# A change to a kernel

A Trainium2 kernel in raw Bass. Each change is traced through the code before it is run; then its result is given, and at the end why.

## The inputs

From the reference program:

~~~python
D_MODEL = 1024
BATCH = 1
SEQ = 512
DEPTH = 2
N_CONV_LAYERS = DEPTH // 2
N_ATTN_LAYERS = DEPTH - N_CONV_LAYERS
CONV_WIDTH = 3
HEAD_DIM = 64
N_HEADS = D_MODEL // HEAD_DIM
BRANCHES = ((128, 1), (512, 4), (2048, 16))
N_BRANCHES = len(BRANCHES)
Q_WIDTH = N_BRANCHES * N_HEADS * HEAD_DIM
D_FF = -(-8 * D_MODEL // (3 * 256)) * 256
ROPE_THETA = 10000.0
RMS_EPS = 1e-6
NEG_INF = -1e30
DEPTH_2 = 1
D_MIX = D_MODEL
N_Q_HEADS = 8
N_KV_HEADS = 2
Q_PER_KV = N_Q_HEADS // N_KV_HEADS
D_ATTN = N_Q_HEADS * HEAD_DIM
D_CONV = D_MIX - D_ATTN
CONV_WIDTH_2 = 31
WINDOW = 128
BLOCK = 128
N_BUCKETS = 32
MAX_EXACT = N_BUCKETS // 2
MAX_DISTANCE = 128
D_FF_2 = int(math.ceil(8 * D_MODEL / 3 / 256) * 256)
EPS = 1e-6
D_Q = N_Q_HEADS * HEAD_DIM
D_KV = N_KV_HEADS * HEAD_DIM
D_IN = D_Q + 2 * D_KV + 2 * D_CONV
_drawn_inputs = setup_inputs
def setup_inputs(seed=0):
    out = dict(first_inputs(seed))
    for name, value in second_inputs(seed + 1).items():
        if name != "x":
            out[name + "_2"] = value
    return out
def setup_inputs(seed=0):
    import zlib
    import numpy as np
    out = dict(_drawn_inputs(seed))
    spreads = {}
    factors = {'ffn_post_g_2': 3.055, 'conv_dw_b_2': 3.68, 'conv_ln_b_2': 7.568, 'attn_sinks_2': 8.0}
    for name, (base, spread) in spreads.items():
        noise = np.random.default_rng([zlib.crc32(name.encode()), seed]).standard_normal(out[name].shape)
        drawn = base * np.exp(spread * noise) if base else spread * noise
        out[name] = __import__('jax').numpy.asarray(drawn.astype(out[name].dtype))
    for name, factor in factors.items():
        out[name] = (out[name] * factor).astype(out[name].dtype)
    return out
~~~

## The kernel

This version passes the check below. Parts that the changes do not touch are left out, as marked.

~~~python
import itertools
import math
from contextlib import ExitStack
import numpy as np
import concourse.bass as bass
from concourse import mybir
F32 = mybir.dt.float32
F32R = mybir.dt.float32r
BF16 = mybir.dt.bfloat16
I32 = mybir.dt.int32
ACT = mybir.ActivationFunctionType
ALU = mybir.AluOpType
AX = mybir.AxisListType
P = 128
S = 512
D = 1024
KC = D // P
D_FF = 2816
FC = D_FF // P
# ... lines 20 to 26 left out
CB = C2 // P
PE_BLOCK = CB - 1
PE_TAPS = [16, 15]
# ... lines 30 to 36 stand in the diff
CONV_OUT = CONV_IN + 12
FFN_A = CONV_OUT + 4
DOWN_A = FFN_A + FC
QKV = DOWN_A + FC // 2
ATT_OUT = QKV + 4 * GROUP
FFN_B = ATT_OUT + 4
DOWN_B = FFN_B + FC
IN2 = DOWN_B + FC // 2
DIAG2 = IN2 + 7
OUT2A = DIAG2 + 2
PW2 = OUT2A + 2
OUT2B = PW2 + 1
FFN_C = OUT2B + 2
DOWN_C = FFN_C + FC
UNITS = DOWN_C + FC // 2
# ... lines 52 to 57 left out
G_MIX_PRE, G_MIX_POST, G_FFN_PRE, G_FFN_POST = 0, 16, 32, 48
# ... lines 59 to 65 left out
LNG = CDB + CB
# ... lines 67 to 69 left out
POST_GAIN = [None, G_MIX_POST, G_FFN_POST, G_MIX_POST + KC, G_FFN_POST + KC, G2_MIX_POST, G2_FFN_POST]
LAST_ROWS = [None, FFN_A - 1, QKV - 1, FFN_B - 1, IN2 - 1, FFN_C - 1, UNITS - 1]
KEPT = [(), (1, 2, 3), (1, 2, 3), (), (1, 2, 3), (), (1, 2, 3, 4, 5, 6, 7)]
# ... lines 73 to 78 stand in the diff
    return 3 if u - 2 in LAST_ROWS[1:] else u % 2
PI_CLAMP = 3.1415925
TWO_PI_1, TWO_PI_2, TWO_PI_3 = 6.28125, 1.9350051879882812e-3, 3.0199159819567528e-7
class SelfOrder:
    def __init__(self, eng, sem):
        self.eng, self.sem, self.n, self.i, self.per = eng, sem, 0, None, 0
    def mark(self, ins):
        ins.then_inc(self.sem, 1)
        self.n += 1
# ... lines 88 to 90 left out
    def wait(self, back=0):
        self.eng.wait_ge(self.sem, self.value(back))
# ... lines 93 to 129 left out
def program(nc, x_t, pos, w_all, par, par2, masks, ident_c, zr_c, rel, onehot, skew, out_t):
    ctx = ExitStack()
    with ctx:
        cursor = [-(-nc.sbuf_base // 32) * 32]
        def sb(name, shape, dt=F32, at=None):
            size = int(np.prod(shape[1:])) * (2 if dt == BF16 else 4)
            if at is None:
                at = cursor[0]
                cursor[0] += -(-size // 32) * 32
            assert at + size <= nc.sbuf_usable_end, (name, at + size)
            return nc.alloc_sbuf_tensor_at(name, shape, dt, offset=at)
# ... lines 141 to 147 left out
        x_hi = sb("x_hi", [P, KC, S], F32R)
        x_lo = sb("x_lo", [P, KC, S], F32R)
        part = sb("part", [P, KC, S], at=x_hi_at)
        region = cursor[0]
# ... lines 152 to 157 left out
        K16 = KC * S * 4
# ... lines 159 to 176 left out
        u2 = sb("u2", [P, CB, S + 32], at=u2_at)
        c2_at = u2_at + CB * (S + 32) * 4
# ... lines 179 to 184 stand in the diff
        cos_t = sb("cos_t", [P, S])
        sin_t = sb("sin_t", [P, S])
        par_s = sb("par_s", [P, PCOLS])
        mask_b = sb("mask_b", [P, 3 * P], BF16)
        ident = sb("ident", [P, P])
        ident_b = sb("ident_b", [P, P], BF16)
        zr = sb("zr", [P, P + 3])
        ones = sb("ones", [P, P])
        eps_t = sb("eps_t", [P, 1])
        r_col = sb("r_col", [P, 8])
        st = sb("st", [P, 96])
        ACC, TMP, RQ = 0, 3, 5
# ... lines 197 to 209 left out
        PADDED = TAPS2 - 1 + S
        u_hi = sb("u_hi", [P, PADDED], F32R, at=region + K16 + 4 * S * 4)
        u_lo = sb("u_lo", [P, PADDED], F32R, at=region + 2 * K16 + 4 * S * 4)
# ... lines 213 to 219 left out
        bank = [ctx.enter_context(nc.psum_tensor(f"bank{i}", [P, S], F32)) for i in range(8)]
        w_landed = [sem(f"w_landed{p}") for p in range(2)]
        w_rounded = sem("w_rounded")
        w_split = sem("w_split")
        unit_done = sem("unit_done")
# ... lines 225 to 238 left out
        ysq_done = sem("ysq_done")
        yacc_done = sem("yacc_done")
        ystat_done = sem("ystat_done")
        yr_ready = sem("yr_ready")
        h_ready = sem("h_ready")
        xhi_done = sem("xhi_done")
        x_ready = sem("x_ready")
        xsq_done = sem("xsq_done")
        xacc_done = sem("xacc_done")
        xstat_done = sem("xstat_done")
        xr_ready = sem("xr_ready")
        mixf_ready = sem("mixf_ready")
        mixhi_done = sem("mixhi_done")
        mix_ready = sem("mix_ready")
# ... lines 253 to 258 left out
        rcol_ps = sem("rcol_ps")
        rcol_ready = sem("rcol_ready")
# ... lines 261 to 288 left out
        conv_ready = sem("conv_ready")
        gated = sem("gated")
        uhi_done = sem("uhi_done")
        ulo_done = sem("ulo_done")
        pe_conv_taken = sem("pe_conv_taken")
# ... lines 294 to 297 left out
        part_done = sem("part_done")
        part_saved = sem("part_saved")
# ... lines 300 to 302 left out
        ln_sum = sem("ln_sum")
# ... lines 304 to 326 left out
        def gain(col):
            return par_s[:, col:col + 1]
# ... lines 329 to 337 left out
        def _(sp):
# ... lines 339 to 348 left out
            sp.dma_start(onehot_s[0:33, :], onehot).then_inc(tables_loaded, 16)
            sp.dma_start(pos_i[:], pos.to_broadcast([P, S])).then_inc(tables_loaded, 16)
            with sp.Fori(1, UNITS // 2) as i:
                for p in range(2):
                    sp.wait_ge(w_split, 2 * i + (p - 1))
                    sp.dma_start(w_raw[p][:], w_all[2 * i + p]).then_inc(w_landed[p], 16)
# ... lines 355 to 361 stand in the diff
        def _(pool):
            pool.memset(ones[:], 1.0).then_inc(consts_ready, 1)
# ... lines 364 to 376 left out
        def _(act):
            order = SelfOrder(act, act_order)
            def round_unit(u, i=None, per=0):
                p = u % 2
# ... lines 381 to 387 stand in the diff
                round_parts(u, parts_of(u), True)
            def round_parts(u, parts, last):
                for part, g in parts:
                    ins = nc.scalar.activation(w_hi[slot(u)][:, part], w_raw[u % 2][:, part], ACT.Copy,
                                               scale=1.0 if g is None else g)
# ... lines 393 to 399 left out
            def rstd(stat, out, width, ready):
                order.link(nc.scalar.activation(out, stat, ACT.Ln, bias=eps_t[:], scale=1.0 / width))
                nc.scalar.activation(out, out, ACT.Exp, scale=-0.5).then_inc(ready, 1)
            def post_norm(t):
                for i, m in enumerate(Y_ORDER[t]):
                    if m not in KEPT[t]:
                        act.wait_ge(y_copied, copied_count(t, i))
                    elif i < KC - 1:
                        act.wait_ge(y_done, 7 * (t - 1) + i + 1)
                    else:
                        act.wait_ge(unit_done, LAST_ROWS[t] + 1)
                    if i >= 3:
                        act.wait_ge(yacc_done, 6 * (t - 1) + i - 2)
                    dst = work[:, ACC if i == 0 else 1 + i % 2, :]
                    nc.scalar.activation(dst, bank[m][:] if m in KEPT[t] else y[:, m, :],
# ... lines 415 to 438 stand in the diff
                    act.wait_ge(evac, run(i, 4, ev + l + 1))
                    for m in range(2):
                        nc.scalar.activation(work[:, 2 + m, :], work[:, m, :], ACT.Silu).then_inc(silu_done, 1)
                    if not first:
                        round_unit(u0 + l + 2, i, 4)
                    for m in range(2):
# ... lines 445 to 451 stand in the diff
                    pair(2, i)
# ... lines 453 to 463 left out
            for n in range(PIECES):
                act.wait_ge(first_landed[n], 16 * 3)
                for p in range(2):
                    ins = nc.scalar.activation(w_hi[p][:, piece(n)], w_raw[p][:, piece(n)], ACT.Copy)
                    if n == PIECES - 1:
                        ins.then_inc(w_rounded, 1)
# ... lines 470 to 476 stand in the diff
                    for n, dst in enumerate((sin_t, cos_t)):
                        act.wait_ge(angle_ready, n + 1)
                        nc.scalar.activation(dst[:], (work[:, 4, :], work[:, 5, :])[n], ACT.Sin).then_inc(trig_done, 1)
# ... lines 480 to 498 left out
            def attend(group, pair, name):
# ... lines 500 to 512 left out
                elif name == "V3":
                    for a in range(2):
# ... lines 515 to 519 left out
                        nc.scalar.activation(ln_l[o_rows, a, :], ln_l[o_rows, a, :], ACT.Exp,
                                             scale=-1.0).then_inc(at_rl, 1)
            def move_qk(group):
                act.wait_ge(rope_done, 6 * group + 6)
                for half in range(2):
                    for j in range(4):
# ... lines 526 to 532 stand in the diff
                u0 = QKV + GROUP * g
                round_unit(u0)
# ... lines 535 to 581 left out
            for l in range(7):
                if l in (1, 3):
# ... lines 584 to 590 stand in the diff
                    nc.scalar.activation(u_hi[:], u2[:, PE_BLOCK, 0:PADDED],
                                         ACT.Copy).then_inc(uhi_done, 1)
# ... lines 593 to 607 left out
            for t in range(4):
# ... lines 609 to 617 left out
                for n in range(4):
                    if n % 2 == 0:
                        act.wait_ge(b_trans, 2 * t + n // 2 + 1)
                    dst = pt2[:, n, :].rearrange("p (h k) -> p h k", h=2)[:, :, lo:256]
                    nc.scalar.activation(dst, bank[4 + n % 2][:].rearrange("p (h k) -> p h k", h=2)[:, :, lo:256],
                                         ACT.Copy).then_inc(b_ptcopy, 1)
                if t < 3:
                    exponentials(t + 1)
# ... lines 626 to 648 stand in the diff
            for b in range(CB):
                act.wait_ge(ln_scaled, b + 1)
                nc.scalar.activation(c2[:, b, :], c2[:, b, :], ACT.Silu, bias=par2_s[:, LNB + b:LNB + b + 1],
                                     scale=par2_s[:, LNG + b:LNG + b + 1]).then_inc(z_done, 1)
# ... lines 653 to 659 stand in the diff
            for m in range(4):
                if m < 3:
                    act.wait_ge(pw_done, m + 1)
                else:
                    act.wait_ge(unit_done, PW2 + 1)
# ... lines 665 to 674 left out
        def _(dve):
            order = SelfOrder(dve, dve_order)
            v = nc.vector
            def rest_unit(u, i=None, per=0):
                p = u % 2
                dve.wait_ge(w_rounded, run(i, per, u + 1))
                rest_parts(u, parts_of(u), True)
# ... lines 682 to 685 left out
            def rest_parts(u, parts, last):
                p = slot(u)
                for part, g in parts:
                    hi, raw = w_hi[p][:, part].bitcast(F32), w_raw[u % 2][:, part]
                    if g is None:
                        ins = v.tensor_tensor(w_lo[p][:, part], raw, hi, ALU.subtract)
                    else:
                        ins = v.scalar_tensor_tensor(w_lo[p][:, part], raw, g, hi, ALU.mult, ALU.subtract)
# ... lines 694 to 700 stand in the diff
                else:
# ... lines 702 to 714 stand in the diff
                    if m not in KEPT[t]:
                        if i < KC - 1:
                            dve.wait_ge(y_done, 7 * (t - 1) + i + 1)
                        else:
                            dve.wait_ge(unit_done, last + 1)
                    if m in KEPT[t]:
                        pass
                    elif t == 3:
                        v.tensor_tensor(y[:, m, :], part[:, m, :], bank[m][:], ALU.add).then_inc(y_copied, 1)
                    elif t != 5:
                        v.tensor_copy(y[:, m, :], bank[m][:]).then_inc(y_copied, 1)
                    elif m < 4:
                        v.tensor_copy(y[:, m, :], bank[OUT2_BANK[m]][:]).then_inc(y_copied, 1)
                    else:
                        dve.wait_ge(part_saved, m - 3)
                        v.tensor_tensor(y[:, m, :], y[:, m, :], bank[OUT2_BANK[m]][:], ALU.add).then_inc(y_copied, 1)
                    if i >= 2:
                        dve.wait_ge(ysq_done, KC * (t - 1) + i)
                        if i > 2:
                            dve.wait_ge(yacc_done, 6 * (t - 1) + i - 2)
                        v.tensor_tensor(work[:, ACC, :], work[:, ACC, :], work[:, 1 + (i - 1) % 2, :],
# ... lines 736 to 762 stand in the diff
                n = 2 * ((l + 2) % 4)
                return bank[n], bank[n + 1]
            def ffn(u0, ev, t, sil):
                def pair(l, i=None, first=False):
                    dve.wait_ge(unit_done, run(i, 4, u0 + l + 1))
# ... lines 768 to 777 left out
                    order.wait()
# ... lines 779 to 785 stand in the diff
                        v.tensor_tensor(ff_lo[:, c, :], work[:, 4 + m, :], ff_hi[:, c, :].bitcast(F32),
                                        ALU.subtract).then_inc(ff_ready, 1)
                dve.wait_ge(xr_ready, t + 1)
# ... lines 789 to 802 left out
            for n in range(PIECES):
                for p in range(2):
# ... lines 805 to 810 left out
                    if n == PIECES - 1:
                        ins.then_inc(w_split, 1)
                    elif p:
                        ins.then_inc(first_split, 1)
# ... lines 815 to 822 stand in the diff
            v.tensor_copy(ident_b[:], ident[:]).then_inc(casts_ready, 1)
            dve.wait_ge(b_row, 1)
            v.tensor_scalar(erow[0:8, :], bank[2][0:8, 0:384], HD ** 0.5, None, ALU.mult).then_inc(b_rowcopied, 1)
# ... lines 826 to 901 left out
            transition(2)
# ... lines 903 to 912 stand in the diff
                    dve.wait_ge(rope_done, 6 * group + lam)
                v.scalar_tensor_tensor(turned[:, 0, :], b[0][:], f, cos_t[:], ALU.mult, ALU.mult)
                return v.scalar_tensor_tensor(turned[:, 3, :], b[0][:], f, sin_t[:], ALU.mult, ALU.mult)
            def rotate_second(lam, b, group):
                br, is_k = lam // 2, lam % 2
                f = 1.0 if is_k else HD ** -0.5
                dst = [qk_next[:, 4 * br + 2 * is_k + n, :] for n in range(2)]
# ... lines 920 to 943 left out
            def attend(group, pair, name):
# ... lines 945 to 1003 left out
                elif name == "OUT":
                    for a in range(2):
# ... lines 1006 to 1008 left out
                        dst = o_t[rows, blk, :].rearrange("p (n r) -> p r n", r=4)
                        v.tensor_tensor(dst, bank[6 + a][rows, :].rearrange("p (r n) -> p r n", r=4),
                                        ln_l[rows, a, :].rearrange("p (r n) -> p r n", r=4),
                                        ALU.mult).then_inc(at_out, 1)
            for lam in range(GROUP):
                if lam < 7:
                    dve.wait_ge(unit_done, QKV + lam + 1)
                if lam < 6:
# ... lines 1017 to 1028 stand in the diff
            for g in range(1, 4):
                u0 = QKV + GROUP * g
                if g > 1:
                    rest_unit(u0)
                dve.wait_ge(unit_done, u0)
# ... lines 1034 to 1100 left out
            def conv_taps(n):
                for tap, b in [taps.pop(0) for _ in range(min(n, len(taps)))]:
                    w = par2_s[:, CDW + tap * CB + b:CDW + tap * CB + b + 1]
                    src = u2[:, b, tap:tap + S]
                    if tap == 0:
                        ins = v.tensor_scalar(c2[:, b, :], src, w, par2_s[:, CDB + b:CDB + b + 1], ALU.mult, ALU.add)
                    else:
                        order.wait(1)
                        ins = v.scalar_tensor_tensor(c2[:, b, :], src, w, c2[:, b, :], ALU.mult, ALU.add)
                    order.mark(ins)
            for l in range(7):
# ... lines 1112 to 1121 left out
                elif l in (4, 5):
                    order.mark(scaled(q2[:, 2 * (l - 4), :], b[0][:]))
                    scaled(q2[:, 2 * (l - 4) + 1, :], b[1][:]).then_inc(evac, 1)
# ... lines 1125 to 1131 stand in the diff
                if l in (1, 3):
                    dve.wait_ge(evac, EV_IN2 + l)
                    order.wait()
                    for m in range(2):
                        dve.wait_ge(sig_done, l + m)
                        ins = v.tensor_tensor(u2[:, l - 1 + m, TAPS2 - 1:TAPS2 - 1 + S], work[:, m, :],
                                              work[:, 4 + m, :], ALU.mult)
                        if l == 3 and m == 1:
                            ins.then_inc(gated, 1)
# ... lines 1141 to 1152 stand in the diff
                dve.wait_ge(b_scores, t + 1)
# ... lines 1154 to 1160 left out
            def tile_lo(t):
                dve.wait_ge(mixhi_done, 2 * KC + t + 1)
                cols = slice(t * P, (t + 1) * P)
                v.tensor_tensor(mix_lo[:, 0:4, cols], bank[6][:].rearrange("p (b c) -> p b c", b=4),
                                mix_hi[:, 0:4, cols].bitcast(F32), ALU.subtract).then_inc(mix_ready, 1)
            dve.wait_ge(bias_loaded, 16 * 8)
# ... lines 1167 to 1173 stand in the diff
                if t:
# ... lines 1175 to 1181 left out
                for hh in range(4):
                    v.tensor_scalar(x[:, hh, lo:256], x[:, hh, lo:256], rl2[:, hh:hh + 1], None,
# ... lines 1184 to 1200 stand in the diff
                dve.wait_ge(ln_sq, b + 1)
                v.tensor_tensor(c2[:, b, :], c2[:, b, :], work[:, 5, :], ALU.mult).then_inc(ln_scaled, 1)
# ... lines 1203 to 1209 stand in the diff
                v.tensor_tensor(mix_lo[:, 4 + m, :], bank[m][:], mix_hi[:, 4 + m, :].bitcast(F32),
                                ALU.subtract).then_inc(mix_ready, 1)
            rest_unit(OUT2B + 1)
            rest_unit(FFN_C)
# ... lines 1214 to 1220 stand in the diff
            def products(out, w, hi, lo, start, stop, flip=False, **kw):
# ... lines 1222 to 1226 left out
            def weights(u, at, n=P):
                return w_hi[slot(u)][:, at:at + n], w_lo[slot(u)][:, at:at + n]
# ... lines 1229 to 1233 left out
            def banks_of(l):
                n = 2 * ((l + 2) % 4)
                return bank[n], bank[n + 1]
            def unit(u, l, ev, i=None, per=0, hi=None, lo=None):
                pe.wait_ge(w_split, run(i, per, u + 1))
                if l >= 4:
                    pe.wait_ge(evac, run(i, per, ev + l - 3))
                for m in range(2):
# ... lines 1242 to 1255 stand in the diff
                            pe.wait_ge(first_split, k // 2 + 1)
# ... lines 1257 to 1284 stand in the diff
                            ins = block_of(u0 + l, m, banks_of(l), range(KC))
                        ins.then_inc(unit_done, 1)
            def rows(u, c, hi, lo, start=False, i=None, taken={}, banks=range(KC)):
                pe.wait_ge(w_split, run(i, 2, u + 1))
# ... lines 1289 to 1296 left out
            def last_rows(t, u, c, hi, lo, banks=range(KC), parts=(0, 1)):
                pe.wait_ge(w_split, u + 1)
                for i, m in enumerate(Y_ORDER[t]):
# ... lines 1300 to 1304 left out
                        ins.then_inc(y_done, 1)
# ... lines 1306 to 1314 stand in the diff
                    rows(u0 + c, c, ff_hi, ff_lo, start=c == 0, taken={0: ev - 2, 4: ev - 1, 6: ev} if c == 0 else {})
# ... lines 1316 to 1321 left out
            def projection(t, u0, ev, ready):
                for c in range(4):
                    pe.wait_ge(mix_ready, ready[c])
# ... lines 1325 to 1327 left out
                             banks=[4, 5, 6, 7, 0, 1, 2, 3] if c == 0 else range(KC))
# ... lines 1329 to 1335 stand in the diff
            pe.wait_ge(b_rowcopied, 1)
            for l in range(2, 12):
                unit(CONV_IN + l, l, EV_CONV)
# ... lines 1339 to 1349 stand in the diff
                    cols = slice(t * P, (t + 1) * P)
                    for k in range(KC):
                        ins = products(V0_BANKS[t // 2][:, (t % 2) * 256:(t % 2) * 256 + 256], weights(u, k * 256, 256),
                                       x_hi[:, k, cols], x_lo[:, k, cols], k == 0, k == KC - 1, flip=True)
                ins.then_inc(unit_done, 1)
# ... lines 1355 to 1363 left out
            def attend(group, pair, name):
# ... lines 1365 to 1430 left out
                elif name == "FACTORPERM":
                    pe.wait_ge(at_cm, cnt(1, 1))
                    for r in range(4):
                        ins = mm(bank[5][:, 0:8], zr[:, 3 - r:3 - r + P], cm[:, 8 * r:8 * r + 8],
                                 start=r == 0, stop=r == 3)
# ... lines 1436 to 1444 stand in the diff
            v12_unit(QKV + 8, 1)
# ... lines 1446 to 1508 left out
            for m in range(KC):
# ... lines 1510 to 1515 left out
                products(bank[m][:], weights(ATT_OUT + 3, m * P), mix_hi[:, 6, :], mix_lo[:, 6, :], True, False)
            pe.wait_ge(mix_ready, 2 * KC)
# ... lines 1518 to 1525 stand in the diff
            def conv_pe(count):
                for n, j in [diagonals.pop(0) for _ in range(count)]:
                    tap = PE_TAPS[0] * n + j
                    if j == 0:
                        pe.wait_ge(w_split, DIAG2 + n + 1)
# ... lines 1531 to 1554 left out
            for t in range(4):
# ... lines 1556 to 1583 left out
                if t < 2:
# ... lines 1585 to 1618 stand in the diff
                ins = attention_rows(1, m, OUT2_BANK[m], False)
            ins.then_inc(unit_done, 1)
            pe.wait_ge(w_split, PW2 + 1)
            pe.wait_ge(ln_r, 1)
            pe.wait_ge(part_saved, 4)
# ... lines 1624 to 1748 left out
~~~

## The check

Each version is built for the chip and then run in the instruction-level simulator with its race detector on. The run must end, and the outputs must be finite and agree with the reference within bounds. A version can fail by a data race, a semaphore race, a deadlock, NaN or inf, wrong values, a read of memory that it has not written, or a refusal by the build. The simulator fills memory that was never written with NaN and refuses most reads of bytes that still belong to an earlier tile.

## Change 1, to the kernel above

~~~diff
--- before.py
+++ after.py
@@ -30,7 +30,7 @@
 OUT2_BANK = [4, 5, 6, 7, 0, 1, 2, 3]
 UNIT = 2048
 GROUP = 9
-WARM = 30
+WARM = 13
 MOVE = 8 * 16
 PIECES = 4
 CONV_IN = 0
@@ -73,6 +73,11 @@
 Y_ORDER = [[4, 5, 6, 7, 0, 1, 2, 3] if len(kept) == 3 else list(range(KC)) for kept in KEPT]
 def copied_count(t, i):
     return sum(KC - len(kept) for kept in KEPT[1:t]) + i + 1
+HALVES = [slice(0, S // 2), slice(S // 2, S)]
+def blocks_ready(t, m):
+    return (KC + 1) * (t - 1) + m + 2
+def rounded_count(t, m):
+    return m + 1 if t == 0 else KC + blocks_ready(t, m)
 def slot(u):
     if u - 1 in LAST_ROWS[1:]:
         return 2
@@ -179,6 +184,7 @@
         c2 = sb("c2", [P, CB, S], at=c2_at)
         bias2 = sb("bias2", [P, 8, 256], at=c2_at + CB * S * 4)
         par2_s = sb("par2_s", [P, P2COLS], at=c2_at + CB * S * 4 + 8192)
+        sq = sb("sq", [P, KC, S], at=region + K16)
         work_at = cursor[0]
         work = sb("work", [P, 6, S])
         r_pre = sb("r_pre", [P, S])
@@ -355,7 +361,7 @@
             sp.wait_ge(w_split, UNITS - 2)
             sp.dma_start(w_raw[0][:], w_all[UNITS - 1]).then_inc(w_landed[0], 16)
             for m in range(KC):
-                sp.wait_ge(h_ready, KC * 5 + m + 1)
+                sp.wait_ge(h_ready, (KC + 1) * 5 + m + 1)
                 sp.dma_start(out_t[m], h[:, m, :]).then_inc(out_written, 16)
             sp.wait_ge(out_written, 16 * KC)
         @block.gpsimd
@@ -381,7 +387,7 @@
                 act.wait_ge(w_landed[p], run(i, 8 * per, 16 * (u // 2)))
                 if u - 1 in LAST_ROWS[1:]:
                     act.wait_ge(unit_done, u - 2)
-                elif u - 2 in LAST_ROWS[1:] or u - 3 in LAST_ROWS[1:]:
+                elif any(u - n in LAST_ROWS[1:] for n in (2, 3, 4)):
                     act.wait_ge(unit_done, u - 3)
                 elif u >= 2:
                     act.wait_ge(unit_done, run(i, per, u - 1))
@@ -415,24 +421,37 @@
                                          ACT.Square).then_inc(ysq_done, 1)
                     if i == 2 and t < 6:
                         round_unit(LAST_ROWS[t] + 3)
-                act.wait_ge(ystat_done, t)
-                rstd(bank[0][:], work[:, RQ, :], D, yr_ready)
-            def pre_norm_block(t, m):
+                for hf in range(2 if t < 6 else 1):
+                    act.wait_ge(ystat_done, 2 * t - 1 + hf)
+                    c = HALVES[hf] if t < 6 else slice(0, S)
+                    rstd(bank[5 * hf][:, c], work[:, RQ, c], D, yr_ready)
+            def pre_norm_hi(t, m, c=slice(0, S)):
                 scale = 1.0 if PRE_GAIN[t] is None else gain(PRE_GAIN[t] + m)
-                nc.scalar.activation(x_hi[:, m, :], h[:, m, :], ACT.Copy, scale=scale).then_inc(xhi_done, 1)
-                if m >= 3:
-                    act.wait_ge(xacc_done, 7 * t + m - 2)
-                dst = work[:, ACC if m == 0 else 1 + m % 2, :]
+                nc.scalar.activation(x_hi[:, m, c], h[:, m, c], ACT.Copy, scale=scale).then_inc(xhi_done, 1)
+            def pre_norm_square(t, m):
+                if t:
+                    dst = sq[:, m, :]
+                else:
+                    if m >= 3:
+                        act.wait_ge(xacc_done, m - 2)
+                    dst = work[:, ACC if m == 0 else 1 + m % 2, :]
                 nc.scalar.activation(dst, h[:, m, :], ACT.Square).then_inc(xsq_done, 1)
             def pre_norm_rstd(t):
                 if t == 0:
                     round_unit(2)
+                else:
+                    round_unit(LAST_ROWS[t] + 4)
                 act.wait_ge(xstat_done, t + 1)
                 rstd(bank[3][:], r_pre[:], D, xr_ready)
             def pre_norm(t):
-                for m in range(KC):
-                    act.wait_ge(h_ready, KC * (t - 1) + m + 1)
-                    pre_norm_block(t, m)
+                for hf in range(2):
+                    act.wait_ge(h_ready, blocks_ready(t, 0) - 1 + hf)
+                    pre_norm_hi(t, 0, HALVES[hf])
+                pre_norm_square(t, 0)
+                for m in range(1, KC):
+                    act.wait_ge(h_ready, blocks_ready(t, m))
+                    pre_norm_hi(t, m)
+                    pre_norm_square(t, m)
                 pre_norm_rstd(t)
             def ffn(u0, ev, n, sil):
                 def pair(l, i=None, first=False):
@@ -445,7 +464,8 @@
                         act.wait_ge(fff_ready, run(i, 4, sil + l + m + 1))
                         c = l + m if i is None else 4 * i + (l + m)
                         nc.scalar.activation(ff_hi[:, c, :], work[:, 4 + m, :], ACT.Copy).then_inc(ffhi_done, 1)
-                    round_unit(u0 + l + 3, i, 4)
+                    if not first:
+                        round_unit(u0 + l + 3, i, 4)
                 nc.scalar.preload_act_table(ACT.Silu)
                 pair(0, first=True)
                 with act.Fori(0, (FC - 2) // 4) as i:
@@ -470,7 +490,8 @@
                     elif p:
                         ins.then_inc(first_rounded, 1)
                 for m in (2 * n, 2 * n + 1):
-                    pre_norm_block(0, m)
+                    pre_norm_hi(0, m)
+                    pre_norm_square(0, m)
             pre_norm_rstd(0)
             for l in range(12):
                 if l == 5:
@@ -526,7 +547,7 @@
                         at = 64 * (j % 2) + 32 * half
                         act.dma_start(qk[at:at + 32, j // 2::2, :],
                                       qk_next[32 * j:32 * j + 32, half::2, :]).then_inc(qk_moved, 16)
-            for lam in range(1, GROUP - 2):
+            for lam in range(2, GROUP - 2):
                 round_unit(QKV + lam + 2)
             move_qk(0)
             for g in range(1, 4):
@@ -584,7 +605,7 @@
                     for m in range(2):
                         act.wait_ge(evac, EV_IN2 + l + 1)
                         nc.scalar.activation(work[:, 4 + m, :], work[:, 2 + m, :], ACT.Sigmoid).then_inc(sig_done, 1)
-                if l:
+                if l > 1:
                     round_unit(IN2 + l + 2)
                 if l == 4:
                     act.wait_ge(gated, 1)
@@ -626,23 +647,24 @@
                     tile_hi(t)
                 if t == 0:
                     round_unit(OUT2A)
-                elif t == 2:
+                elif t == 3:
                     act.wait_ge(unit_done, DIAG2 + 2)
                     nc.scalar.activation(c2[:, PE_BLOCK, :], bank[7][:], ACT.Identity,
                                          bias=par2_s[:, CDB + PE_BLOCK:CDB + PE_BLOCK + 1]).then_inc(pe_conv_taken, 1)
                     round_unit(OUT2A + 1)
             tile_hi(3)
+            def save_part(n):
+                act.wait_ge(part_done, n + 1)
+                nc.scalar.activation(y[:, 4 + n, :], bank[2 + n % 2][:], ACT.Copy).then_inc(part_saved, 1)
+            for n in range(2):
+                save_part(n)
             act.wait_ge(ln_sum, 1)
             nc.scalar.activation(work[:, 4, :], bank[0][:], ACT.Copy, scale=1.0 / C2).then_inc(ln_mean, 1)
             for b in range(CB):
                 act.wait_ge(ln_cent, b + 1)
                 nc.scalar.activation(ln_squares[:, 2 * b:2 * b + 2, :].rearrange("p a n -> p (a n)"),
                                      c2[:, b, :], ACT.Square).then_inc(ln_sq, 1)
-            def save_part(n):
-                act.wait_ge(part_done, n + 1)
-                nc.scalar.activation(y[:, 4 + n, :], bank[2 + n % 2][:], ACT.Copy).then_inc(part_saved, 1)
-            for n in range(2):
-                save_part(n)
+            round_unit(PW2)
             nc.scalar.preload_act_table_set("natural_log_exp_and_others")
             act.wait_ge(ln_var, 1)
             rstd(bank[1][:], work[:, 5, :], C2, ln_r)
@@ -653,7 +675,6 @@
                 act.wait_ge(z_done, b + 1)
                 nc.scalar.activation(x_hi[:, b, :], c2[:, b, :], ACT.Copy).then_inc(zhi_done, 1)
             nc.scalar.preload_act_table_set("natural_log_exp_and_others")
-            round_unit(PW2)
             for n in range(2, 4):
                 save_part(n)
             round_unit(OUT2B)
@@ -694,7 +715,7 @@
                 if last:
                     ins.then_inc(w_split, 1)
             def xlo(t, m):
-                dve.wait_ge(xhi_done, KC * t + m + 1)
+                dve.wait_ge(xhi_done, rounded_count(t, m))
                 hi = x_hi[:, m, :].bitcast(F32)
                 if PRE_GAIN[t] is None:
                     ins = v.tensor_tensor(x_lo[:, m, :], h[:, m, :], hi, ALU.subtract)
@@ -702,13 +723,21 @@
                     ins = v.scalar_tensor_tensor(x_lo[:, m, :], h[:, m, :], gain(PRE_GAIN[t] + m), hi,
                                                  ALU.mult, ALU.subtract)
                 ins.then_inc(x_ready, 1)
-            def xadd(t, m):
+            def xadd(m):
                 if m < 1:
                     return
-                dve.wait_ge(xsq_done, KC * t + m + 1)
+                dve.wait_ge(xsq_done, m + 1)
                 if m > 1:
-                    dve.wait_ge(xacc_done, 7 * t + m - 1)
+                    dve.wait_ge(xacc_done, m - 1)
                 v.tensor_tensor(work[:, ACC, :], work[:, ACC, :], work[:, 1 + m % 2, :], ALU.add).then_inc(xacc_done, 1)
+            def xadd_pair(t, n):
+                dve.wait_ge(xsq_done, KC * t + 2 * n + 2)
+                if n > 1:
+                    dve.wait_ge(xacc_done, 7 + 4 * (t - 1) + n - 1)
+                v.tensor_tensor(sq[:, 0:2, :], sq[:, 0:2, :], sq[:, 2 * n:2 * n + 2, :], ALU.add).then_inc(xacc_done, 1)
+            def xadd_last(t):
+                dve.wait_ge(xacc_done, 7 + 4 * (t - 1) + 3)
+                v.tensor_tensor(sq[:, 0, :], sq[:, 0, :], sq[:, 1, :], ALU.add).then_inc(xacc_done, 1)
             def post_norm(t):
                 last = LAST_ROWS[t]
                 for i, m in enumerate(Y_ORDER[t]):
@@ -736,27 +765,33 @@
                                         ALU.add).then_inc(yacc_done, 1)
                 if last + 2 < UNITS:
                     rest_unit(last + 2)
-                dve.wait_ge(yr_ready, t)
-            def residual(t, m):
-                src = bank[m][:] if m in KEPT[t] else y[:, m, :]
-                order.mark(v.scalar_tensor_tensor(work[:, TMP + m % 2, :], src, gain(POST_GAIN[t] + m),
-                                                  work[:, RQ, :], ALU.mult, ALU.mult))
-                if t < 6 and m == 1:
-                    xlo(t, 0)
+                if t == 6:
+                    dve.wait_ge(yr_ready, 2 * 5 + 1)
+            def residual(t, m, c=slice(0, S)):
+                src = bank[m][:, c] if m in KEPT[t] else y[:, m, c]
+                order.mark(v.scalar_tensor_tensor(work[:, TMP + m % 2, c], src, gain(POST_GAIN[t] + m),
+                                                  work[:, RQ, c], ALU.mult, ALU.mult))
                 order.wait()
-                v.tensor_tensor(h[:, m, :], h[:, m, :], work[:, TMP + m % 2, :], ALU.add).then_inc(h_ready, 1)
+                v.tensor_tensor(h[:, m, c], h[:, m, c], work[:, TMP + m % 2, c], ALU.add).then_inc(h_ready, 1)
             def transition(t):
                 post_norm(t)
+                for hf in range(2):
+                    dve.wait_ge(yr_ready, 2 * t - 1 + hf)
+                    residual(t, 0, HALVES[hf])
+                for m in range(1, KC):
+                    residual(t, m)
+                    xlo(t, m - 1)
+                    if m in (4, 6):
+                        xadd_pair(t, m // 2 - 1)
+                xlo(t, KC - 1)
+                xadd_pair(t, 3)
+                xadd_last(t)
+                for n in (3, 4):
+                    rest_unit(LAST_ROWS[t] + n)
+            def transition_end():
+                post_norm(6)
                 for m in range(KC):
-                    residual(t, m)
-                    if t < 6 and m >= 2:
-                        xlo(t, m - 1)
-                        xadd(t, m - 2)
-                if t < 6:
-                    xlo(t, KC - 1)
-                    xadd(t, KC - 2)
-                    xadd(t, KC - 1)
-                    rest_unit(LAST_ROWS[t] + 3)
+                    residual(6, m)
             def scaled(dst, src, r=None):
                 return v.tensor_tensor(dst, src, r_pre[:] if r is None else r, ALU.mult)
             def banks_of(l):
@@ -779,7 +814,8 @@
                     v.tensor_tensor(work[:, 4, :], work[:, 4, :], work[:, 2, :], ALU.mult).then_inc(fff_ready, 1)
                     dve.wait_ge(evac, run(i, 4, ev + l + 2))
                     v.tensor_tensor(work[:, 5, :], work[:, 5, :], work[:, 3, :], ALU.mult).then_inc(fff_ready, 1)
-                    rest_unit(u0 + l + 3, i, 4)
+                    if not first:
+                        rest_unit(u0 + l + 3, i, 4)
                     for m in range(2):
                         dve.wait_ge(ffhi_done, run(i, 4, sil + l + m + 1))
                         c = l + m if i is None else 4 * i + (l + m)
@@ -815,8 +851,8 @@
                 for m in (2 * n, 2 * n + 1):
                     xlo(0, m)
                 for m in range(max(1, 2 * n - 1), 2 * n + 1) if n else ():
-                    xadd(0, m)
-            xadd(0, KC - 1)
+                    xadd(m)
+            xadd(KC - 1)
             rest_unit(2)
             dve.wait_ge(tables_loaded, 16 * 6)
             v.tensor_copy(mask_b[:], mask_f[:]).then_inc(casts_ready, 1)
@@ -903,10 +939,7 @@
             dve.wait_ge(xr_ready, 3)
             v.tensor_tensor(cos_t[:], cos_t[:], r_pre[:], ALU.mult)
             order.mark(v.tensor_tensor(sin_t[:], sin_t[:], r_pre[:], ALU.mult))
-            dve.wait_ge(rcol_ps, 1)
-            v.tensor_copy(r_col[:], bank[2][:, 0:8]).then_inc(rcol_ready, 1)
             v.memset(cm, 0.0).then_inc(at_out, 1)
-            dve.wait_ge(rcol_ready, 1)
             def rotate_first(lam, b, group):
                 f = 1.0 if lam % 2 else HD ** -0.5
                 if group or lam:
@@ -1017,12 +1050,14 @@
                     rotate_first(lam, banks_of(lam), 0)
                     rotate_second(lam, banks_of(lam), 0)
                 elif lam == 6:
+                    v.tensor_copy(r_col[:], bank[2][:, 0:8]).then_inc(rcol_ready, 1)
+                    dve.wait_ge(rcol_ready, 1)
                     order.wait()
                     take_v0()
                 if lam == 3:
                     for b in range(3):
                         order.mark(v.memset(v1s[b][:, :, :, HD:2 * HD], 1.0))
-                if 1 <= lam <= GROUP - 3:
+                if 2 <= lam <= GROUP - 3:
                     rest_unit(QKV + lam + 2)
                 if lam == 7:
                     rest_unit(QKV + GROUP)
@@ -1125,7 +1160,7 @@
                 else:
                     order.mark(scaled(k2[:], b[0][:]))
                     scaled(work[:, 0, :], b[1][:]).then_inc(evac, 1)
-                if l:
+                if 1 < l < 6:
                     rest_unit(IN2 + l + 2)
                 if l == 1:
                     order.mark(v.memset(u2[:, :, 0:TAPS2 - 1], 0.0))
@@ -1141,12 +1176,12 @@
                         else:
                             order.mark(ins)
                     order.wait()
-                if 1 <= l < 6:
-                    if l == 5:
-                        dve.wait_ge(uhi_done, 1)
-                        v.tensor_tensor(u_lo[:], u2[:, PE_BLOCK, 0:PADDED], u_hi[:].bitcast(F32),
-                                        ALU.subtract).then_inc(ulo_done, 1)
-                    conv_taps((8, 11, 10, 11, 10)[l - 1])
+                if 1 <= l < 5:
+                    conv_taps((8, 11, 10, 11)[l - 1])
+                elif l == 6:
+                    dve.wait_ge(uhi_done, 1)
+                    v.tensor_tensor(u_lo[:], u2[:, PE_BLOCK, 0:PADDED], u_hi[:].bitcast(F32),
+                                    ALU.subtract).then_inc(ulo_done, 1)
             def logits(t):
                 lo = P if t == 0 else 0
                 x, nm2 = p2s[t % 2], nm2s[t % 2]
@@ -1167,7 +1202,8 @@
             logits(0)
             dve.wait_ge(v_turned, 1)
             v.tensor_copy(v2[:].rearrange("p t c -> p (t c)"), bank[4][:]).then_inc(v2_ready, 1)
-            conv_taps(8)
+            rest_unit(DIAG2 + 1)
+            conv_taps(9)
             for t in range(4):
                 lo = P if t == 0 else 0
                 x = p2s[t % 2]
@@ -1184,17 +1220,19 @@
                                     ALU.mult).then_inc(b_prob_dve, 1)
                 if t < 3:
                     logits(t + 1)
-                conv_taps(9)
-                if t in (0, 2):
-                    rest_unit(OUT2A + t // 2)
-                if t == 3:
-                    assert not taps, len(taps)
-                    order.wait()
-                    v.tensor_copy(st[:, 64:65], st[:, 0:1]).then_inc(conv_ready, 1)
+                    conv_taps(9)
+            rest_unit(OUT2A)
+            conv_taps(11)
             tile_lo(3)
+            rest_unit(OUT2A + 1)
+            conv_taps(6)
+            assert not taps, len(taps)
+            order.wait()
+            v.tensor_copy(st[:, 64:65], st[:, 0:1]).then_inc(conv_ready, 1)
             dve.wait_ge(ln_mean, 1)
             for b in range(CB):
                 v.tensor_tensor(c2[:, b, :], c2[:, b, :], work[:, 4, :], ALU.subtract).then_inc(ln_cent, 1)
+            rest_unit(PW2)
             dve.wait_ge(ln_r, 1)
             for b in range(CB):
                 dve.wait_ge(ln_cent, b + 1)
@@ -1203,7 +1241,6 @@
             for b in range(CB):
                 dve.wait_ge(zhi_done, b + 1)
                 v.tensor_tensor(x_lo[:, b, :], c2[:, b, :], x_hi[:, b, :].bitcast(F32), ALU.subtract).then_inc(z_ready, 1)
-            rest_unit(PW2)
             rest_unit(OUT2B)
             for m in range(4):
                 dve.wait_ge(mixhi_done, 2 * KC + 4 + m + 1)
@@ -1214,7 +1251,7 @@
             transition(5)
             ffn(FFN_C, EV_FFN_C, 5, 2 * FC)
             down(DOWN_C)
-            transition(6)
+            transition_end()
         @block.tensor
         def _(pe):
             mm = nc.tensor.matmul
@@ -1242,14 +1279,35 @@
                     ins = block_of(u, m, banks_of(l), range(KC), hi, lo)
                 ins.then_inc(unit_done, 1)
             def xstat(t):
-                pe.wait_ge(xacc_done, 7 * (t + 1))
-                mm(bank[3][:], ones[:], work[:, 0, :], start=True, stop=True).then_inc(xstat_done, 1)
-            def first_units(t, u):
+                pe.wait_ge(xacc_done, 7 + 4 * t)
+                mm(bank[3][:], ones[:], sq[:, 0, :] if t else work[:, 0, :], start=True, stop=True).then_inc(xstat_done, 1)
+            def seam_products(u, k, part, x, c=slice(0, S)):
+                for l in range(2):
+                    for m in range(2):
+                        ins = mm(banks_of(l)[m][:, c], weights(u + l, k * 256 + m * P)[part], x[:, k, c],
+                                 start=k == 0 and part == 0 and x is x_hi and c.start == 0,
+                                 stop=k == KC - 1 and x is x_lo, skip_group_check=True)
+                    if k == KC - 1 and x is x_lo:
+                        ins.then_inc(unit_done, 1)
+            def seam_units(t, u):
+                for _ in range(WARM):
+                    mm(bank[4][:, 0:3 * P], ident_b[:], mask_b[:], start=True, stop=True)
+                pe.wait_ge(w_split, u + 2)
+                for hf in range(2):
+                    pe.wait_ge(xhi_done, rounded_count(t, 0) - 1 + hf)
+                    for part in range(2):
+                        seam_products(u, 0, part, x_hi, HALVES[hf])
+                for k in range(1, KC):
+                    pe.wait_ge(xhi_done, rounded_count(t, k))
+                    for part in range(2):
+                        seam_products(u, k, part, x_hi)
+                    pe.wait_ge(x_ready, KC * t + k)
+                    seam_products(u, k - 1, 0, x_lo)
+                pe.wait_ge(x_ready, KC * (t + 1))
+                seam_products(u, KC - 1, 0, x_lo)
+                xstat(t)
+            def first_units(u):
                 early = 5
-                if t:
-                    for _ in range(WARM):
-                        mm(bank[4][:, 0:3 * P], ident_b[:], mask_b[:], start=True, stop=True)
-                    pe.wait_ge(w_split, u + 2)
                 def first_piece(k):
                     if k % 2 == 0:
                         if k // 2 < PIECES - 1:
@@ -1257,28 +1315,28 @@
                         else:
                             pe.wait_ge(w_split, 2)
                 for k in range(early):
-                    if t == 0:
-                        first_piece(k)
-                    pe.wait_ge(x_ready, KC * t + k + 1)
+                    first_piece(k)
+                    pe.wait_ge(x_ready, k + 1)
                     for l in range(2):
                         for m in range(2):
                             block_of(u + l, m, banks_of(l), [k])
                 for l in range(2):
                     for k in range(early, KC):
                         if l == 0:
-                            if t == 0:
-                                first_piece(k)
-                            pe.wait_ge(x_ready, KC * t + k + 1)
+                            first_piece(k)
+                            pe.wait_ge(x_ready, k + 1)
                         for m in range(2):
                             ins = block_of(u + l, m, banks_of(l), [k])
                     ins.then_inc(unit_done, 1)
                     if l == 0:
-                        xstat(t)
-                pe.wait_ge(xr_ready, t + 1)
+                        xstat(0)
+                pe.wait_ge(xr_ready, 1)
             def ffn(t, u0, ev):
-                first_units(t, u0)
+                seam_units(t, u0)
                 with pe.Fori(0, (FC - 2) // 4) as i:
                     for l in range(2, 6):
+                        if l == 3:
+                            pe.wait_ge(xr_ready, t + 1)
                         pe.wait_ge(w_split, run(i, 4, u0 + l + 1))
                         pe.wait_ge(evac, run(i, 4, ev + max(l - 3, 0)))
                         for m in range(2):
@@ -1306,9 +1364,17 @@
                     else:
                         ins.then_inc(unit_done, 1)
                 pe.wait_ge(yacc_done, 6 * t)
-                mm(bank[0][:], ones[:], work[:, 0, :], start=True, stop=False)
+                if t == 6:
+                    mm(bank[0][:], ones[:], work[:, 0, :], start=True, stop=False)
+                    pe.wait_ge(ysq_done, KC * t)
+                    mm(bank[0][:], ones[:], work[:, 2, :], start=False, stop=True).then_inc(ystat_done, 1)
+                    return
+                for hf in range(2):
+                    mm(bank[5 * hf][:, HALVES[hf]], ones[:], work[:, 0, HALVES[hf]], start=True, stop=False)
                 pe.wait_ge(ysq_done, KC * t)
-                mm(bank[0][:], ones[:], work[:, 2, :], start=False, stop=True).then_inc(ystat_done, 1)
+                for hf in range(2):
+                    mm(bank[5 * hf][:, HALVES[hf]], ones[:], work[:, 2, HALVES[hf]], start=False,
+                       stop=True).then_inc(ystat_done, 1)
             def down(t, u0, ev, base):
                 for c in range(2):
                     pe.wait_ge(ff_ready, base + 2 * c + 2)
@@ -1329,7 +1395,7 @@
                     else:
                         last_rows(t, u0 + c, c, mix_hi, mix_lo)
             pe.wait_ge(consts_ready, 2)
-            first_units(0, CONV_IN)
+            first_units(CONV_IN)
             pe.wait_ge(tables_loaded, 16 * 6)
             mm(bank[2][0:8, 0:384], rel_s[0:33, :], onehot_s[0:33, :], start=True, stop=True).then_inc(b_row, 1)
             pe.wait_ge(casts_ready, 2)
@@ -1339,11 +1405,7 @@
             projection(1, CONV_OUT, EV_FFN_A, [2, 4, 6, 8])
             ffn(1, FFN_A, EV_FFN_A)
             down(2, DOWN_A, EV_QKV, 0)
-            first_units(2, QKV)
-            for n in range(8):
-                cols = slice(n, S, 4) if n < 4 else slice((n - 4) * P, (n - 3) * P)
-                ins = mm(bank[2][:, n:n + 1], r_pre[0:1, cols], ones[0:1, 0:1], start=True, stop=True)
-            ins.then_inc(rcol_ps, 1)
+            seam_units(2, QKV)
             def v0_unit(u):
                 pe.wait_ge(w_split, u + 1)
                 for t in range(4):
@@ -1436,9 +1498,13 @@
                     ins.then_inc(at_perm, 1)
             for lam in range(2, 6):
                 if lam == 3:
-                    pe.wait_ge(rcol_ready, 1)
+                    pe.wait_ge(xr_ready, 3)
                 unit(QKV + lam, lam, EV_QKV)
             pe.wait_ge(evac, EV_QKV + 4)
+            for n in range(8):
+                cols = slice(n, S, 4) if n < 4 else slice((n - 4) * P, (n - 3) * P)
+                ins = mm(bank[2][:, n:n + 1], r_pre[0:1, cols], ones[0:1, 0:1], start=True, stop=True)
+            ins.then_inc(rcol_ps, 1)
             v0_unit(QKV + 6)
             pe.wait_ge(evac, EV_QKV + 6)
             v12_unit(QKV + 7, 0)
@@ -1518,8 +1584,10 @@
             last_rows(3, ATT_OUT + 3, 3, mix_hi, mix_lo, parts=(1,))
             ffn(3, FFN_B, EV_FFN_B)
             down(4, DOWN_B, EV_IN2, FC)
-            first_units(4, IN2)
+            seam_units(4, IN2)
             for l in range(2, 7):
+                if l == 3:
+                    pe.wait_ge(xr_ready, 5)
                 unit(IN2 + l, l, EV_IN2)
             pe.wait_ge(evac, EV_IN2 + 7)
             diagonals = [(n, j) for n in range(2) for j in range(PE_TAPS[n])]
@@ -1585,34 +1653,37 @@
                     scores2(t + 2)
             assert not diagonals
             pe.wait_ge(b_logits, 4)
-            pe.wait_ge(conv_ready, 1)
-            pe.wait_ge(pe_conv_taken, 1)
-            for b in range(CB):
-                ins = mm(bank[0][:], ones[:], c2[:, b, :], start=b == 0, stop=b == CB - 1)
-            ins.then_inc(ln_sum, 1)
             def attention_rows(c, m, b, start):
                 for kk in range(2):
                     n = 2 * c + kk
                     ins = products(bank[b][:], weights(OUT2A + c, kk * D + m * P), mix_hi[:, n, :], mix_lo[:, n, :],
                                    start and kk == 0, m >= 4 and c == 1 and kk == 1)
                 return ins
+            pe.wait_ge(w_split, OUT2A + 1)
+            pe.wait_ge(mix_ready, 2 * KC + 4)
+            for m in (0, 1):
+                attention_rows(0, m, OUT2_BANK[m], True)
             pe.wait_ge(w_split, OUT2A + 2)
-            pe.wait_ge(mix_ready, 2 * KC + 4)
             for m in (4, 5):
                 for c in range(2):
                     ins = attention_rows(c, m, m - 2, c == 0)
                 ins.then_inc(part_done, 1)
+            pe.wait_ge(conv_ready, 1)
+            pe.wait_ge(pe_conv_taken, 1)
+            for b in range(CB):
+                ins = mm(bank[0][:], ones[:], c2[:, b, :], start=b == 0, stop=b == CB - 1)
+            ins.then_inc(ln_sum, 1)
+            for m in (2, 3):
+                attention_rows(0, m, OUT2_BANK[m], True)
+            for m in (6, 7):
+                pe.wait_ge(part_saved, m - 5)
+                ins = attention_rows(0, m, m - 4, True)
+            ins.then_inc(unit_done, 1)
             for b in range(CB):
                 pe.wait_ge(ln_sq, b + 1)
                 ins = mm(bank[1][:], ones[:], ln_squares[:, 2 * b:2 * b + 2, :].rearrange("p a n -> p (a n)"),
                          start=b == 0, stop=b == CB - 1)
             ins.then_inc(ln_var, 1)
-            for m in range(4):
-                attention_rows(0, m, OUT2_BANK[m], True)
-            for m in (6, 7):
-                pe.wait_ge(part_saved, m - 5)
-                ins = attention_rows(0, m, m - 4, True)
-            ins.then_inc(unit_done, 1)
             for m in (6, 7):
                 attention_rows(1, m, m - 4, False).then_inc(part_done, 1)
             for m in range(4):
~~~

### Trace

1. The hunks in order.
- WARM goes from 30 to 13. HALVES, `blocks_ready` and `rounded_count` are new.
- `sq` [P,8,S] is 16 KiB placed at region+K16.
- SP's `h_ready` target uses KC+1 per seam.
- `round_unit` gets the case u-4.
- ACT `post_norm` takes rstd in halves from banks 0 and 5. The pre_norm pieces are split and squares go to `sq`. The next unit, LAST_ROWS+4, is rounded there.
- ACT ffn, QKV and IN2 drop one rounding each.
- ACT conv take and OUT2A+1 move to t==3. `save_part` moves up, and so does PW2.
- DVE gets `xlo`, `xadd_pair`, `xadd_last` and a half residual, and drops the matching rests.
- The r_col copy moves to lam 6, `u_lo` to l==6, and taps and rests are redistributed.
- PE gets `seam_units`, half stats, later xr waits, moved rcol products and reordered OUT2A rows.

2. Counts. `h_ready` adds 2+7=9 per seam. `blocks_ready(1,0)`=2 and `(1,7)`=9; `(2,0)`=11. ACT waits 1 and 2 for the halves at t=1. SP waits 45+m+1 after five seams, and `transition_end` adds 8. `xhi_done` is 8 from t=0 and then 9 per seam: `rounded_count(1,0)`=10, and PE waits 9 then 10. `yr_ready` and `ystat_done` reach 10 after t=5; t=6 waits 11 on both. All agree.

3. Square sums. t=0 leaves `xacc_done` at 7. Each seam adds 3 pairs and one last, which is 4. Pair n=2 waits 7+4(t-1)+1, n=3 waits +2, and last waits +3. PE `xstat` waits 7+4t, which is 11 at t=1. Pair n waits 2n+2 squares of its seam, and ACT needs only h blocks already issued: at m=4 the pair wants squares 0..3. No cycle forms.

4. Do the stats in bank 5 collide with the seam products? Products for l=0 write banks 4 and 5. They wait for `xhi_done`, whose first half is issued on ACT after both calls of `rstd(bank[5 * hf][:, c], ...)`. ACT is FIFO, Exp consumes Ln's output through `order.link`, and the increment comes later. Is bank 5 free when the stat is written? PE waits `yacc_done` 6t. That covers adds of blocks 1..6 and therefore the copy of bank 5 for t=1,2,4 (i=1), t=3 (i=5) and t=5 (m=1). Bank 0 is likewise covered.

5. Accumulation flags. Half 0, k=0, part 0 has start=True, which clears the bits of the whole 2 KiB bank, as the Trainium skill's PSUM page states. Half 1 is first written with start=False; its bits are clear, so it overwrites. Part 1 then adds. Half 1's start would have wiped half 0's bits, but `c.start == 0` excludes it. Later k and all x_lo products add. The stop falls on k=7 with x_lo, where `unit_done` rises once per l. This is correct.

6. Later banks. `xstat` writes bank 3 after `xadd_last`, which follows residual(3), so kept bank 3 is consumed. Unit l=2 writes banks 0 and 1 before xr: the ACT read of bank 0 and residual 1 both precede `xacc_done`. Unit l=3 writes banks 2 and 3 and waits xr t+1 in ffn, 3 in QKV and 5 in IN2. Rstd's read of bank 3 is done by then.

7. x operands. PE waits x_ready 8t+k before x_lo block k-1, then 8(t+1). `xlo` waits the whole block through `rounded_count`. Both closed.

8. Weight slots. LR+1 and LR+2 use slots 2 and 3. LR+4 uses the slot of LR; the new clause waits `unit_done` u-3 = LR+1, so unit LR is finished. Its DMA wants w_split LR+3, given by `rest_unit(last + 2)` in `post_norm`. DVE rests LR+3 and LR+4 after `xadd_last`. FFN's first pair no longer handles u0+3; the loop starts at u0+4. QKV starts at lam 2 with QKV+4, and IN2 at l=2 with IN2+4. DVE leaves DIAG2+1 for after `logits(0)`. The order has no gap.

9. Is `sq` clear of live data? Its blocks 4 and 5 cover `u_hi` at region+K16+8 KiB. `u_hi` is written after `gated`, long after the pairs. `y` must not overlap `sq`, as residuals read it while squares are written. The placement of `y` is left out. FFN and rotary writes come after xr_ready and so after the `sq[:, 0]` read.

10. Half residuals. The multiply is marked, `order.wait()` precedes the add, and `work[:, 3, c]` halves are disjoint. RQ halves are guarded by `yr_ready` 2t-1 and 2t. Later blocks need both, which have been waited. ACT squares block 0 only after both halves of h.

11. r_col. The DVE wait on `rcol_ps` is gone. Can it copy early? At lam 6 DVE waits `unit_done` QKV+7, raised by the last v0 product. The rcol products precede it on PE, and the skill's TensorE page says matmuls complete in program order. Bank 2 was unit 3's, and PE waits evac EV_QKV+4 first; `r_pre` is guarded by the xr wait at lam 3. The remaining question is whether v0 or the two v12 units write bank 2 before the copy. V0_BANKS and v12's banks are left out. The evac +6 wait fits v12 in banks 4 to 7. This stays the thinnest point.

12. Taps. The new counts are 8+11+10+11+9+27+11+6 = 93 = 31·3, so the assert holds if CB is 4. The old sum of 94 was clipped by `min`. Same-block taps keep their spacing; `order.wait()` precedes `conv_ready`.

13. DIAG2+1 is now split after `v_turned`. A cycle would need PE to start tap 16 before `b_scores` 1 and `v_turned`. Those counts are left out. ACT's round of OUT2A at t=0 wants only DIAG2 done, and its DMA wants only DIAG2 split. At t=3 OUT2A+1 needs `unit_done` DIAG2+2 and the split of DIAG2+1, both earlier.

14. Output rows. m=0,1 go to banks 4 and 5 after `mix_ready` 2KC+4, past the last ptcopy on ACT. Bank 7 (m=3) is written after `pe_conv_taken`. Bank 6 was read by `tile_lo(3)`. Parts 4 and 5 use banks 2 and 3 and are saved before m=6,7, which wait `part_saved` 1 and 2. `save_part` needs only part_done, issued before PE's `conv_ready` wait, so there is no cycle. PE raises `unit_done` for OUT2A before waiting for `ln_sq`; ACT's PW2 rounding comes after the squares. All c=0 products precede that increment.

15. `save_part` now writes y[4:6] while taps still read `u2`. An overlap would race. `u_hi` and `u_lo` sit at region+K16+8 KiB and region+2·K16+8 KiB, and `u2_at` is separate and left out. Nothing printed shows an overlap.

16. Every printed count, slot and bank closes. The riskiest new access is DVE's unguarded read of bank 2 at lam 6, closed by `unit_done` on the later v0 product if v0 and v12 stay off bank 2. After it come the early `save_part` and the late DIAG2+1 split. The forecast is a pass.

Verdict before the run: it passes the check (chance of passing: 75 in 100).

### Result

The version failed with a data race.

~~~text
RaceCondition: Single-core race (core 0)
READ(cos_t_90) without proper synchronization with prior op WRITE(cos_t_90) which is DVE instruction #356, but this READ is only synchronized with DVE instructions through #339.
Prior Instruction I-2614 : DVE TensorTensor wait:S[xr_ready]>=3 out=[dt.float32@cos_t_90_set:[[512, 128], [1, 512]]] in=[dt.float32@cos_t_90_set:[[512, 128], [1, 512]], dt.float32@r_pre_89_set:[[512, 128], [1, 512]]] op=AluOpType.mult 
Current Instruction I-2618 : DVE TensorScalarPtr wait:S[unit_done]>=50 out=[dt.float32@turned_74_set:[[2048, 128], [1, 512]]] in=[dt.float32@bank4_set:[[512, 128], [1, 512]], 0.125, dt.float32@cos_t_90_set:[[512, 128], [1, 512]]] op0=AluOpType.mult reverse0=False op1=AluOpType.mult reverse1=False apply_transpose=False is_tensor_scalar_addr=False is_scalar_tensor_tensor=True is_tensor_tensor_scan=False negate_second_output=False 
~~~

## Trying a fix

The race is DVE against itself. I-2614, DVE #356, writes cos_t after xr_ready 3. I-2618 reads it for turned. Its unit_done 50 is QKV+1, with QKV = 49, and 0.125 is the query factor, so this is rotate_first at lam 0. Even with this wait, DVE is synchronized with its own instructions only through #339. The change removed dve.wait_ge(rcol_ready, 1) before the rotations. That increment came from the r_col copy, issued after both table multiplies, so its wait also proved them finished. At group 0, lam 0, rope_done is skipped. sin_t, read next, has the same gap. The repair can supply a wait on the later multiply. Its order.mark already exists, so order.wait() after memset(cm) covers both tables and leaves the r_col copy at lam 6, where it keeps its own wait.

~~~diff
--- before.py
+++ after.py
@@ -941,4 +941,5 @@
             order.mark(v.tensor_tensor(sin_t[:], sin_t[:], r_pre[:], ALU.mult))
             v.memset(cm, 0.0).then_inc(at_out, 1)
+            order.wait()
             def rotate_first(lam, b, group):
                 f = 1.0 if lam % 2 else HD ** -0.5
~~~

The sin_t mark follows the cos_t multiply on DVE, so waiting for it orders both writes before the lam 0 reads. The wait needs only DVE work already issued, changes no count or space and can close no cycle. The risk lies in faults that this early stop hid: bank 2 at lam 6, the overlap of sq or the early save_part with unprinted buffers, and the late DIAG2+1 split. A pass is still more likely than not. Chance of passing: 82 in 100.

The patched version passed the check.

The pass confirms that `order.wait()` on the existing `sin_t` mark supplies the missing order; the patched version was not run on a chip. It cures the fault and keeps the `r_col` copy at lam 6. It gives up only the freedom for the lam 0 rotary reads to start before the table products finish. The wait could equally stand before the `memset` of `cm`, or after lam 0's `unit_done` wait. That `order.wait()` waits for the last mark rests on left-out lines of `SelfOrder`.

## Why change 1 failed

Before the change the `rcol_ready` wait protected these reads. On a chip, the `sin_t` product and the memset stand between for `cos_t`, and the memset and the first rotary product for `sin_t`, so staleness is unproven there.

The trace in hindsight. Step 11 failed. It noted "The DVE wait on `rcol_ps` is gone" and asked only about the copy: whether it might come early, and whether bank 2 might be overwritten before it. The neighbouring `dve.wait_ge(rcol_ready, 1)` left this place in the same hunk, and its other effect was never listed.

The bank 2 order that step 11 called thin was no fault: `unit_done` QKV+7 follows the rcol products in PE program order, and the patched version passed with that read unchanged. Steps 6 and 10 hold, and neither touches this race.

The tap sum in step 12 recounts to 93 for the new version and 94 offered for the old one: 50+8+36. Step 16's list of counts, slots and banks leaves out the order of DVE's own writes and reads. Its forecast of a pass, and its choice of the bank 2 read as the riskiest access, were wrong.

To carry over. When a same-engine semaphore wait is removed or moved with its instruction, list every earlier write on that engine that it also covered, and find the wait that now stands before each read of those bytes.
